# A change to a kernel

A Trainium2 kernel in Tile. Each change is traced through the code before it is run; then its result is given, and at the end why.

## The inputs

From the reference program:

~~~python
D_MODEL = 1024
BATCH = 1
SEQ = 512
DEPTH = 1
CHUNK = 64
POOL_WIDTH = 1024
POOL_WINDOWS = (2, 4, 8, 16)
POOL_GROUPS = len(POOL_WINDOWS)
POOL_GROUP_WIDTH = POOL_WIDTH // POOL_GROUPS
HGRN_WIDTH = 1024
HGRN_EXPAND = 128
HGRN_HEADS = HGRN_WIDTH // HGRN_EXPAND
HGRN_HEAD_V = HGRN_WIDTH // HGRN_HEADS
MIX_WIDTH = POOL_WIDTH + HGRN_WIDTH
IN_WIDTH = 2 * POOL_WIDTH + 4 * HGRN_WIDTH
EPS = 1e-6
GRID_W = 64
CTX_LEN = 256
D_MIX = D_MODEL
C_CONV = D_MIX // 2
CONV_K = 31
N_HEADS = 8
QK_NOPE = 64
QK_ROPE = 32
V_DIM = 64
Q_LORA = 384
KV_LORA = 256
D_FF = 2816
FFN_K = 3
Q_BLOCK = 128
ROPE_THETA = 10000.0
LN_EPS = 1e-5
ALPHA = (2 * DEPTH) ** 0.25
BETA = (8 * DEPTH) ** -0.25
D_IN = 2 * C_CONV + Q_LORA + KV_LORA + QK_ROPE
SOFTMAX_SCALE = (QK_NOPE + QK_ROPE) ** -0.5
_drawn_inputs = setup_inputs
def setup_inputs(seed=0):
    out = dict(first_inputs(seed))
    for name, value in second_inputs(seed + 1).items():
        if name != "x":
            out[name + "_2"] = value
    return out
def setup_inputs(seed=0):
    import zlib
    import numpy as np
    out = dict(_drawn_inputs(seed))
    spreads = {}
    factors = {'ada_b': 4.357,
     'pool_scale': 5.366,
     'hgrn_norm_w': 4.186,
     'norm_post_w': 3.524,
     'ctx_2': 7.958,
     'b_ada_2': 3.485,
     'conv_dw_b_2': 8.0,
     'conv_ln_g_2': 7.4,
     'conv_ln_b_2': 40.026,
     'q_norm_g_2': 8.0,
     'kv_norm_g_2': 8.0,
     'b_o_2': 5.389,
     'ln1_b_2': 2.683,
     'ffn_dw_b_2': 8.0,
     'b_down_2': 5.698,
     'ln2_b_2': 2.823}
    for name, (base, spread) in spreads.items():
        noise = np.random.default_rng([zlib.crc32(name.encode()), seed]).standard_normal(out[name].shape)
        drawn = base * np.exp(spread * noise) if base else spread * noise
        out[name] = __import__('jax').numpy.asarray(drawn.astype(out[name].dtype))
    for name, factor in factors.items():
        out[name] = (out[name] * factor).astype(out[name].dtype)
    return out
~~~

## The kernel

This version passes the check below. Parts that the changes do not touch are left out, as marked.

~~~python
import concourse.bass as bass
import concourse.tile as tile
from concourse import mybir
F32 = mybir.dt.float32
F32R = mybir.dt.float32r
U8 = mybir.dt.uint8
AF = mybir.ActivationFunctionType
ALU = mybir.AluOpType
AX = mybir.AxisListType
PSUM = bass.MemoryType.PSUM
S = 512
D = 1024
P = 128
KD = D // P
NT = S // P
HEADS = 8
CTX = 256
NCT = CTX // P
NKT = NCT + NT
QL = 384
KVL = 256
DFF = 2816
NFF = DFF // P
CONVK = 31
PADC = 16
VPW = 15 + S + 15
POOLW = (2, 4, 8, 16)
PADP = 16
EPS = 1e-6
# ... lines 30 to 38 stand in the diff
    _at[0] += n
    return _at[0]
for _n, _k in (("c", 8), ("c2", 8), ("cc", 8), ("npw", 8), ("ab", 24), ("lbp", 8), ("hnw", 1),
               ("psc", 8), ("b2", 48), ("cw", 4 * CONVK), ("cb", 4), ("clg", 4), ("clb", 4),
               ("qg", 3), ("kg", 2), ("l1g", 8), ("l1b", 8), ("fw", 3 * 2 * NFF), ("fb", 2 * NFF)):
    NCOL = _cols(_n, _k)
ROWS = ("ab_gate", "npost", "b2_g1", "b2_g2", "b_o", "l1g", "l1b", "b_down", "l2g", "l2b")
class Kern:
    def __init__(self, tc, a):
        self.tc, self.nc, self.a = tc, tc.nc, a
        self.items, self.emitted, self.subs, self.taken = [], 0, [], 0
        self.LA = 2
# ... lines 51 to 56 stand in the diff
        st = p.tile([P, 2048], F32, tag="st", bufs=2, name=f"st{self.emitted}")
        self.nc.sync.dma_start(st[:, :n], ap)
        return st
    def add_w(self, ap, sub, where="ring"):
        self.items.append(("w", ap, sub, where))
    def add_fn(self, *fns):
        self.items += [("fn", fn) for fn in fns]
    def emit_next(self):
# ... lines 65 to 70 left out
        _, ap, sub, where = it
        self.finish(3, self.age)
        st = self.stage(ap)
        self.emitted += 1
        pool, tag, bufs = self.slots[where]
# ... lines 76 to 83 stand in the diff
    def fns(self):
        while self.emitted < len(self.items) and self.items[self.emitted][0] == "fn":
            self.emit_next()
        self.finish()
    def w(self, la=None):
        self.ahead(1 + (self.LA if la is None else la))
        r = self.subs[self.taken]
        self.subs[self.taken] = None
        self.taken += 1
        return r
# ... lines 94 to 102 left out
    def pass_time(self, t):
        self.spent += t
        while self.spent >= self.period:
            self.spent -= self.period
            self.tick()
    def mm3(self, out, L, R, first, last):
        mm = self.nc.tensor.matmul
        mm(out, L[0], R[0], start=first, stop=False)
        mm(out, L[0], R[1], start=False, stop=False)
        mm(out, L[1], R[0], start=False, stop=last)
        self.pass_time(out.shape[-1] * (0.65 / 512))
    def ps(self, name):
        return self.p_ps.tile([P, 512], F32, tag="ps", name=name)
    def pz(self, name):
        return self.p_ps.tile([P, 512], F32, tag="z", name=name)
    def small(self, tag, name, n=1):
        return self.p_small.tile([P, n], F32, tag=tag, name=name)
    def col(self, name, i=0, n=1):
        o = COLS[name][0] + i
        return self.cols[:, o:o + n]
    def row(self, t, name, tag=None, bufs=1):
# ... lines 124 to 126 left out
        self.nc.sync.dma_start(t, self.a["rows"][i:i + 1, :].to_broadcast([P, D]))
        return t
# ... lines 129 to 134 stand in the diff
    def bn(self, name):
        return self.small("bn", f"bn_{name}", 18)
    def ln_scale(self, name, st, n):
        mv = self.small("mv", f"mv_{name}", 2)
# ... lines 139 to 145 left out
        self.nc.scalar.activation(dst, src, AF.Identity, bias=nm, scale=rs)
# ... lines 147 to 153 left out
        st = self.stage(ap).rearrange("p (k n) -> p k n", k=KD)
        acc = [self.p_small.tile([P, 256], F32, tag="acc", bufs=3, name=f"acc_{name}_{ci}") for ci in range(len(cvec))]
# ... lines 156 to 163 left out
        while u and (sum(x[0] for x in u) > keep or u[0][1] <= self.emitted - age):
            u.pop(0)[2]()
    def ada_cols(self, name, ap, cvec, use):
        n = len(cvec)
        def fn():
            self.finish(3 - n, 99)
            acc = self.ada_sum(name, ap, cvec)
            def end():
                pt = self.ps(f"pc_{name}")
                sm = self.small("pc", f"sum_{name}", 4)
                for ci in range(n):
                    for j in range(2):
                        i = j * n + ci
                        self.nc.tensor.transpose(pt[:, i * P:(i + 1) * P], acc[ci][:, j * P:(j + 1) * P], self.ident)
                        self.nc.scalar.activation(pt[:, i * P:(i + 1) * P], pt[:, i * P:(i + 1) * P], AF.Copy, accum_out=sm[:, i:i + 1])
                for ci in range(n):
# ... lines 180 to 186 stand in the diff
            st = self.stage(ap[h]).rearrange("p (k n) -> p k n", k=4)
# ... lines 188 to 204 stand in the diff
            self.finish(2, 99)
# ... lines 206 to 212 stand in the diff
    def build(self):
        tc, nc, a = self.tc, self.nc, self.a
        from contextlib import ExitStack
        def pool(name, stack, space=None, bufs=1):
            kw = {} if space is None else {"space": space}
            return stack.enter_context(tc.tile_pool(name=name, bufs=bufs, reuse_waits="tile", **kw))
        with ExitStack() as es:
# ... lines 220 to 226 left out
            with ExitStack() as s1:
                self.p_ps = pool("psA", s1, PSUM, 4)
                with ExitStack() as s2:
# ... lines 230 to 240 left out
                    self.p_f = pool("p1o", s2)
                    self.slots["hx"] = (self.p_f, "hx", 4)
                    cn = self.phase_wout()
                s3 = es.enter_context(ExitStack())
# ... lines 245 to 257 stand in the diff
                self.p_f = pool("p3", s4)
                self.slots["wx"] = (self.p_f, "wx", 8)
                up = self.phase_wo()
            self.p_f = pool("p4", es)
            self.phase_ffn(up)
    def constants(self):
        nc, a, pc = self.nc, self.a, self.p_const
        self.cols = pc.tile([P, NCOL], F32, name="cols")
# ... lines 266 to 273 stand in the diff
        self.rc = pc.tile([P, 4, 16], F32, name="rc")
        self.cosn = pc.tile([P, NT, 16], F32, name="cosn")
        self.sinn = pc.tile([P, NT, 16], F32, name="sinn")
        self.krs = pc.tile([P, NKT, 32], F32, name="krs")
        self.H = self.p_H.tile([P, KD, 2, S], F32R, name="H")
        self.g1 = self.p_H.tile([P, D], F32, name="g1")
        self.g2 = self.p_H.tile([P, D], F32, name="g2")
        self.scr = [[nc.dram_tensor(f"scr{i}_{m}", [P, D], F32, kind="Internal").ap() for m in range(NT)] for i in range(2)]
    def late_constants(self):
        nc, a = self.nc, self.a
        st = self.p_stage.tile([P, 2048], F32, tag="st", bufs=2, name="maskf")
        nc.sync.dma_start(st[:, :64 * MASKED], a["mask"])
        nc.gpsimd.tensor_copy(self.mask.rearrange("p l (c t) -> p l c t", c=NT),
                              st[:, :64 * MASKED].rearrange("p (l t) -> p l t", t=64)[:, :, None, :].to_broadcast([P, MASKED, NT, 64]))
        nc.sync.dma_start(self.rc, a["rc"])
        nc.sync.dma_start(self.cosn, a["cosn"])
        nc.sync.dma_start(self.sinn, a["sinn"])
    def schedule(self):
        nc, a, pc = self.nc, self.a, self.p_const
        A = self.A = pc.tile([P, 8], F32, name="A")
        B = self.B = pc.tile([P, 8], F32, name="B")
        self.A1 = pc.tile([P, 2, 16], F32, name="A1")
        self.A3 = pc.tile([P, 16], F32, name="A3")
        b1 = pc.tile([P, 8], F32, name="b1")
        b21 = pc.tile([P, 16], F32, name="b21")
        ts = nc.vector.tensor_scalar
        nc.vector.scalar_tensor_tensor(b1, self.col("ab", 8, 8), 1.0, self.col("npw", 0, 8), ALU.add, ALU.mult)
# ... lines 301 to 311 stand in the diff
                ts(self.A1[:, ci, k:k + 1], sc, b21[:, k:k + 1], None, ALU.add)
                ts(self.A1[:, ci, 8 + k:9 + k], sh, self.col("b2", k), None, ALU.add)
            return use
        def use_sc2(k):
            def use(ci, sc, sh):
                t = self.small("t2", f"t2_{k}", 2)
                ts(t[:, 0:1], sc, b21[:, 8 + k:9 + k], None, ALU.add)
                ts(t[:, 1:2], sh, self.col("b2", 24 + k), None, ALU.add)
                nc.vector.tensor_tensor(self.A3[:, k:k + 1], t[:, 0:1], self.col("l1g", k), ALU.mult)
                nc.vector.scalar_tensor_tensor(self.A3[:, 8 + k:9 + k], t[:, 0:1], self.col("l1b", k), t[:, 1:2], ALU.mult, ALU.add)
            return use
        def use_gate(j):
            def use(pt):
                g = self.gw[:, j * 256:(j + 1) * 256]
                nc.vector.tensor_tensor(g, pt, g, ALU.add)
                nc.vector.tensor_tensor(g, g, self.row_np[:, j * 256:(j + 1) * 256], ALU.mult)
            return use
        def use_g(which, j):
            def use(pt):
                g = (self.g1 if which == 1 else self.g2)[:, j * 256:(j + 1) * 256]
# ... lines 332 to 338 stand in the diff
        ads2 = [self.ada_cols(f"ads2_{k}", d2[8 + k], (8,), use_sc2(k)) for k in range(8)]
# ... lines 340 to 354 left out
        for j in range(8):
            self.add_w(a["w_out"][j], 1024, "ring" if j < 7 else "mix")
            if 1 <= j < 5:
                self.add_fn(adg[j - 1])
        self.add_w(a["w_kv2"][:, :1728], 864, "mix")
# ... lines 360 to 370 stand in the diff
    def schedule2(self):
        a = self.a
        for j in range(4):
            self.add_w(a["w_o"][j], 1024, "ring" if j < 3 else "wx")
# ... lines 375 to 382 left out
    def start(self):
        nc, a, pc, pf, H = self.nc, self.a, self.p_const, self.p_f, self.H
        self.cs = pc.tile([P, 24], F32, name="cs")
# ... lines 386 to 399 left out
        for m in range(NT):
            if m == 3:
                self.emit_next()
            t = pf.tile([P, D], F32, tag="x", bufs=4, name=f"x{m}")
# ... lines 404 to 410 stand in the diff
                sq = pf.tile([P, S], F32, tag="sq", name=f"sq{m}_{j}")
                nc.scalar.activation(sq, x[m][:, j * S:(j + 1) * S], AF.Square, accum_out=ssq[:, 2 * m + j:2 * m + j + 1])
        for m in range(NT):
            r = self.small("rs", f"rx{m}")
# ... lines 415 to 422 left out
        def take_x(n):
            for k in range(len(xT), n):
                t = pf.tile([P, S], F32, tag="xT", bufs=8, name=f"xTs{k}")
                nc.scalar.activation(t, pts[k], AF.Copy)
                xT.append(t)
# ... lines 428 to 438 stand in the diff
            take_x(KD)
            if j < 0:
                z6 = [(self.pz if i < 4 else self.ps)(f"z6_{i}") for i in range(6)]
# ... lines 442 to 450 left out
    def fh(self, name, n=S):
        return self.p_f.tile([P, PADP + S], F32, tag="fh", bufs=8, name=name)[:, :n]
    def kq(self, name):
        return self.p_f.tile([P, S], F32, tag="kq", bufs=4, name=name)
    def ztile(self, name, psum=None):
        w, H = self.w(), self.H
# ... lines 457 to 461 left out
        H = self.H
# ... lines 463 to 472 left out
        self.nc.scalar.activation(f, f, AF.Identity, bias=self.lb[:, h:h + 1], scale=self.oml[:, h:h + 1])
# ... lines 474 to 487 left out
            t = self.p_mix.tile([P, 1024], F32R, tag="mx", bufs=14, name=f"mix{i}")
# ... lines 489 to 492 left out
        nc, V = self.nc, self.Vm
        tt = nc.vector.tensor_tensor
        kr = self.kq(f"kr{h}")
        nc.scalar.activation(kr, f, AF.Copy, bias=1.0, scale=-1.0)
        qp = self.kq(f"qp{h}")
        tt(qp, q, f, ALU.mult)
        at = self.fh(f"at{h}")
# ... lines 500 to 550 left out
        st = self.fh(f"st{h}")
# ... lines 552 to 562 left out
        on = self.fh(f"on{h}")
# ... lines 564 to 569 left out
        pT = self.ps(f"pT{h}")
# ... lines 571 to 573 left out
        mx = self.fh(f"mx{h}")
# ... lines 575 to 577 left out
        nc, pf, H = self.nc, self.p_f, self.H
        V = self.Vm = [pf.tile([P, D], F32, tag="V", bufs=NT, name=f"V{m}") for m in range(NT)]
# ... lines 580 to 594 left out
        self.width, self.period = 2, 1.45
# ... lines 596 to 607 left out
    def pool_branch(self):
        nc, pf = self.nc, self.p_f
        self.row(self.g1, "b2_g1")
        L = PADP + S
        for g in range(4):
# ... lines 613 to 621 left out
            py = [self.ps(f"py{g}_{j}") for j in range(2)]
            wp = self.w()
            for k in range(2):
                src, w = up[k], 1
                while w < POOLW[g]:
                    s = self.fh(f"s{g}_{k}_{w}", L)
                    lo = 2 * w - 1 if 2 * w < PADP else PADP
                    nc.vector.tensor_tensor(s[:, lo:], src[:, lo:], src[:, lo - w:L - w], ALU.add)
                    src, w = s, 2 * w
                d = self.fh(f"d{g}_{k}")
# ... lines 632 to 641 stand in the diff
                self.put_mix(2 * g + j, mx)
    def to_H(self, name, ms, src, A, B, dst=None):
        nc = self.nc
        n = len(ms)
        tok = slice(ms[0] * P, (ms[-1] + 1) * P)
        nk = 4 // n
        for b in range(KD // nk):
            pt = self.ps(f"tH_{name}{ms[0]}_{b}")
            hf = self.p_f.tile([P, S], F32, tag="hf", bufs=2, name=f"hf_{name}{ms[0]}_{b}")
            for kk in range(nk):
                k = nk * b + kk
# ... lines 653 to 659 stand in the diff
                self.split(self.H[:, ks, 0, tok], self.H[:, ks, 1, tok], hf)
            else:
                for j in range(2):
                    t = dst[2 * b + j]
                    self.split(t[:, :, 0, tok], t[:, :, 1, tok], hf[:, 2 * j:2 * j + 2, :])
    def proj_N(self, name, lhs, nk, half0_done, tok_major, more, beside=None, cut=False):
        ns = nk // 2
        def part(pt, w, s, m, a=0, b=512):
# ... lines 668 to 686 left out
        for m, pt, a, b in right:
# ... lines 688 to 692 left out
    def phase_wout(self):
        nc, a, pf, H = self.nc, self.a, self.p_f, self.H
        tt, stt = nc.vector.tensor_tensor, nc.vector.scalar_tensor_tensor
# ... lines 696 to 701 stand in the diff
            nc.sync.dma_start(t, a["ctx"][i * P:(i + 1) * P, :])
# ... lines 703 to 716 left out
        def lhs(k, m):
            return [t[:, m * P:(m + 1) * P] for t in self.mix[korder[k]]]
# ... lines 719 to 724 left out
        for m, yr, _, _ in self.proj_N("wo1", lhs, 16, half0, 4, 3, beside):
# ... lines 726 to 742 left out
        wk = [self.w(0) for _ in range(3)]
        pc = [self.pz(f"ckc{i}") for i in range(NCT)]
        for i in range(NCT):
            for k in range(KD):
# ... lines 747 to 784 stand in the diff
            for k in range(2):
                self.mm3(pk, lhs(k, i), [t[:, k * 512:(k + 1) * 512] for t in wk], k == 0, k == 1)
# ... lines 787 to 810 stand in the diff
        tt(ts[1], x2, sin, ALU.mult)
        tt(ts[2], x2, cos, ALU.mult)
        tt(ts[3], x1, sin, ALU.mult)
        tt(x1, ts[0], ts[1], ALU.subtract)
        tt(x2, ts[2], ts[3], ALU.add)
    def gate(self, j, za, zg):
        nc, pf, p2 = self.nc, self.p_f, self.p_2
        vp = p2.tile([P, VPW], F32, tag="vp", bufs=4, name=f"vp{j}")
        nc.vector.memset(vp[:, 0:15], 0.0)
        nc.vector.memset(vp[:, 15 + S:], 0.0)
        sg = pf.tile([P, S], F32, tag="hf", bufs=2, name=f"usg{j}")
        nc.scalar.activation(sg, zg, AF.Sigmoid)
        nc.vector.tensor_tensor(vp[:, 15:15 + S], za, sg, ALU.mult)
        ca = p2.tile([P, S], F32, tag="ca", bufs=4, name=f"ca{j}")
        self.vp.append(vp)
        self.ca.append(ca)
        self.bg.append(self.conv(j, vp, ca))
    def conv(self, j, vp, ca):
        nc = self.nc
# ... lines 830 to 836 stand in the diff
        self.yn = []
        for m in range(NT):
            pt = self.ps(f"cvt{m}")
# ... lines 840 to 848 left out
    def conv_out(self, j, pt):
        for i in range(2):
            for m in range(NT):
                self.nc.tensor.transpose(pt[:, i * S + m * P:i * S + (m + 1) * P], self.yn[m][:, (j + i) * P:(j + i + 1) * P], self.ident)
        def end():
            for i in range(2):
                k = j + i
                self.nc.scalar.activation(self.ca[k], pt[:, i * S:(i + 1) * S], AF.Silu, bias=self.col("clb", k), scale=self.col("clg", k))
                self.split(self.H[:, k, 0, :], self.H[:, k, 1, :], self.ca[k])
# ... lines 858 to 885 stand in the diff
            for m in range(NT):
                for kk in range(2):
# ... lines 888 to 928 stand in the diff
                for g in range(2):
                    for k in ks:
# ... lines 931 to 1004 stand in the diff
        nc, a, pf, H = self.nc, self.a, self.p_f, self.H
# ... lines 1006 to 1014 left out
        z, st = {}, {}
# ... lines 1016 to 1025 left out
        def lhs(k, m):
            k = OUT_ORDER[k]
            return H[:, k, 0, m * P:(m + 1) * P], H[:, k, 1, m * P:(m + 1) * P]
# ... lines 1029 to 1033 left out
        for m, zr, _, _ in self.proj_N("wo2", lhs, 8, half0, 4, 2, beside):
# ... lines 1035 to 1048 left out
        nc, a, pf = self.nc, self.a, self.p_f
# ... lines 1050 to 1067 left out
        rows = self.p_stage.tile([P, 2048], F32, tag="st", bufs=2, name="res_rows")
# ... lines 1069 to 1074 left out
        z, st = [], []
# ... lines 1076 to 1089 left out
        def lhs(k, m):
            return act[k][:, 0, m * P:(m + 1) * P], act[k][:, 1, m * P:(m + 1) * P]
# ... lines 1092 to 1123 left out
def pack(i):
# ... lines 1125 to 1128 left out
    cw = i["conv_dw_w_2"][0].reshape(CONVK, 4, P).transpose(2, 1, 0).reshape(P, -1)
# ... lines 1130 to 1132 left out
    parts = [c(i["c"][0]), c(i["c_2"][0]), c(i["c_ctx_2"]), c(i["norm_pre_w"][0]), c(i["ada_b"][0]), c(i["hgrn_lower_bounds"][0]),
             c(i["hgrn_norm_w"][0]), c(i["pool_scale"][0]), c(i["b_ada_2"][0]), cw, c(i["conv_dw_b_2"][0]),
             c(i["conv_ln_g_2"][0]), c(i["conv_ln_b_2"][0]), c(i["q_norm_g_2"][0]), c(i["kv_norm_g_2"][0]),
             c(i["ln1_g_2"][0]), c(i["ln1_b_2"][0]), fw, fb]
# ... lines 1137 to 1155 left out
    last = [x for g in range(4) for x in (u(2 * g), u(2 * g + 1), gp(2 * g), gp(2 * g + 1))]
# ... lines 1157 to 1164 left out
    o["w_u2"] = _pairs(t2[[x for j in range(4) for x in (j, 4 + j)]])
# ... lines 1166 to 1172 stand in the diff
    o["w_up"] = _pairs(_tiles(i["w_up_2"][0])[inter])
    w = i["w_down_2"][0].reshape(NFF, P, 2, 512).transpose(2, 1, 0, 3)
# ... lines 1175 to 1178 left out
    mask = np.zeros((P, MASKED, 64), np.float32)
    for li, cc in enumerate(LEVELS[:MASKED]):
        for col in range(64):
# ... lines 1182 to 1205 left out
~~~

## The check

Each version is built for the chip and then run in the instruction-level simulator with its race detector on. The run must end, and the outputs must be finite and agree with the reference within bounds. A version can fail by a data race, a semaphore race, a deadlock, NaN or inf, wrong values, a read of memory that it has not written, or a refusal by the build. The simulator fills memory that was never written with NaN and refuses most reads of bytes that still belong to an earlier tile. Tile gives a tile its slot at its first write; tiles of one tag take their slots in the order in which the code first writes them, while other ready work may be reordered; a deadlock over slots is found when the kernel is built.

## Change 1, to the kernel above

~~~diff
--- before.py
+++ after.py
@@ -30,9 +30,10 @@
 LN_EPS = 1e-5
 ALPHA = float(2.0 ** 0.25)
 SM_SCALE = float(96.0 ** -0.5)
-OUT_ORDER = (4, 5, 6, 7, 0, 1, 2, 3)
+OUT_ORDER = (4, 5, 6, 7, 2, 3, 0, 1)
 LEVELS = (1, 2, 4, 8, 16, 32, 64)
 MASKED = 5
+NACT = {1: 2, 2: 1}
 COLS = {}
 def _cols(name, n, _at=[0]):
     COLS[name] = (_at[0], n)
@@ -51,6 +52,7 @@
         self.bg, self.turn, self.width = [], 0, 1
         self.spent, self.period = 0.0, 1.3
         self.slots, self.unfinished, self.age = {}, [], 99
+        self.later = None
     def stage(self, ap):
         n = ap.shape[-1]
         p = self.stages[self.emitted % len(self.stages)]
@@ -76,8 +78,12 @@
         for j in range(ap.shape[-1] // sub):
             hi = pool.tile([P, 1024], F32R, tag=tag, bufs=bufs, name=f"wh{i}_{j}")
             lo = pool.tile([P, 1024], F32R, tag=tag, bufs=bufs, name=f"wl{i}_{j}")
-            self.split(hi[:, :sub], lo[:, :sub], st[:, j * sub:(j + 1) * sub])
             self.subs.append((hi, lo))
+            fn = lambda hi=hi, lo=lo, j=j: self.split(hi[:, :sub], lo[:, :sub], st[:, j * sub:(j + 1) * sub])
+            if self.later is None or j == 0:
+                fn()
+            else:
+                self.later.append(fn)
     def ahead(self, n):
         while len(self.subs) < self.taken + n and self.emitted < len(self.items):
             self.emit_next()
@@ -129,6 +135,9 @@
     def split(self, hi, lo, src):
         self.nc.scalar.activation(hi, src, AF.Copy)
         self.nc.vector.tensor_tensor(lo, src, hi.bitcast(F32), ALU.subtract)
+    def split_scaled(self, hi, lo, src, scale):
+        self.nc.scalar.activation(hi, src, AF.Copy, scale=scale)
+        self.nc.vector.scalar_tensor_tensor(lo, src, scale, hi.bitcast(F32), ALU.mult, ALU.subtract)
     def rstd(self, out, ssq, scale, eps, n=1):
         self.nc.vector.tensor_scalar(out, ssq, scale, eps, ALU.mult, ALU.add)
         self.nc.gpsimd.tensor_tensor(out, out, self.mhalf[:, :n], ALU.pow)
@@ -180,7 +189,7 @@
                     use(ci, sm[:, ci:ci + 1], sm[:, n + ci:n + ci + 1])
             self.unfinished.append((n, self.emitted, end))
         return fn
-    def ada_pair(self, name, ap, use):
+    def ada_pair(self, name, ap, use, parts=1):
         nc = self.nc
         state = {}
         def half(h):
@@ -188,17 +197,21 @@
             if h == 0:
                 state["acc"] = self.p_f.tile([P, 512], F32, tag="accp", bufs=2, name=f"acc_{name}")
             acc = state["acc"]
-            for kk in range(4):
-                k = 4 * h + kk
-                if k == 0:
-                    nc.vector.tensor_scalar(acc, st[:, kk, :], self.cs[:, k:k + 1], None, ALU.mult)
-                else:
-                    nc.vector.scalar_tensor_tensor(acc, st[:, kk, :], self.cs[:, k:k + 1], acc, ALU.mult, ALU.add)
-        def end():
-            pt = self.ps(f"pc_{name}")
-            for j in range(4):
-                nc.tensor.matmul(pt[:, j:j + 1], state["acc"][:, j * P:(j + 1) * P], self.ones[:, 0:1], start=True, stop=True)
-            use(pt)
+            w = 512 // parts if h else 512
+            for c in range(0, 512, w):
+                for kk in range(4):
+                    k = 4 * h + kk
+                    if k == 0:
+                        nc.vector.tensor_scalar(acc[:, c:c + w], st[:, kk, c:c + w], self.cs[:, k:k + 1], None, ALU.mult)
+                    else:
+                        nc.vector.scalar_tensor_tensor(acc[:, c:c + w], st[:, kk, c:c + w], self.cs[:, k:k + 1], acc[:, c:c + w], ALU.mult, ALU.add)
+        def end(i):
+            if i == 0:
+                state["pt"] = self.ps(f"pc_{name}")
+            pt = state["pt"]
+            for j in (2 * i, 2 * i + 1):
+                nc.tensor.matmul(pt[:, j:j + 1], state["acc"][:, j * P:(j + 1) * P], self.ones, start=True, stop=True)
+            use(i, pt[:, 2 * i:2 * i + 1], pt[:, 2 * i + 1:2 * i + 2])
         return [lambda: half(0), lambda: half(1)], end
     def ada_row(self, name, ap, cv, use):
         def fn():
@@ -206,7 +219,11 @@
             acc, = self.ada_sum(name, ap, (cv,))
             def end():
                 pt = self.ps(f"pb_{name}")
-                self.nc.tensor.matmul(pt[:, :256], self.ones, acc, start=True, stop=True)
+                hi = self.p_small.tile([P, 256], F32R, tag="acch", bufs=1, name=f"acch_{name}")
+                lo = acc.bitcast(F32R)
+                self.split(hi, lo, acc)
+                self.nc.tensor.matmul(pt[:, :256], self.ones_r, hi, start=True, stop=False)
+                self.nc.tensor.matmul(pt[:, :256], self.ones_r, lo, start=False, stop=True)
                 use(pt[:, :256])
             self.unfinished.append((1, self.emitted, end))
         return fn
@@ -245,13 +262,13 @@
                 self.p_2 = pool("p2", s3)
                 with ExitStack() as s4:
                     self.p_f = pool("p2i", s4)
-                    q3 = self.phase2_in(cn)
+                    qs = self.phase2_in(cn)
             with ExitStack() as s1:
-                self.p_ps = pool("psB", s1, PSUM, 2)
+                self.p_ps = pool("psB", s1, PSUM, 1)
                 self.p_ps2 = pool("psB2", s1, PSUM, 3)
                 with ExitStack() as s4:
                     self.p_f = pool("p2a", s4)
-                    self.attention(*q3)
+                    self.attention(*qs)
             s3.close()
             self.p_ps = pool("psC", es, PSUM, 4)
             with ExitStack() as s4:
@@ -266,8 +283,10 @@
         nc.sync.dma_start(self.cols, a["cols"])
         self.ident = pc.tile([P, P], F32, name="ident")
         nc.sync.dma_start(self.ident, a["ident"])
-        self.ones = pc.tile([P, P], F32, name="ones")
+        self.ones = pc.tile([P, 1], F32, name="ones")
         nc.vector.memset(self.ones, 1.0)
+        self.ones_r = pc.tile([P, P], F32R, name="ones_r")
+        nc.scalar.activation(self.ones_r, self.ident, AF.Identity, bias=self.ones, scale=0.0)
         self.mhalf = pc.tile([P, 4], F32, name="mhalf")
         nc.vector.memset(self.mhalf, -0.5)
         self.mask = pc.tile([P, MASKED, 256], U8, name="mask")
@@ -301,11 +320,14 @@
         ts(b21[:, 0:8], self.col("b2", 8, 8), 1.0, None, ALU.add)
         ts(b21[:, 8:16], self.col("b2", 32, 8), 1.0, None, ALU.add)
         def use_ada1(j):
-            def use(pt):
-                for i in range(2):
-                    k = 2 * j + i
-                    nc.scalar.activation(A[:, k:k + 1], pt[:, 2 * i:2 * i + 1], AF.Identity, bias=b1[:, k:k + 1], scale=self.col("npw", k))
-                    nc.scalar.activation(B[:, k:k + 1], pt[:, 2 * i + 1:2 * i + 2], AF.Identity, bias=self.col("ab", k))
+            def use(i, sc, sh):
+                k = 2 * j + i
+                if j == 0:
+                    nc.vector.scalar_tensor_tensor(A[:, k:k + 1], sc, self.col("npw", k), b1[:, k:k + 1], ALU.mult, ALU.add)
+                    nc.vector.tensor_tensor(B[:, k:k + 1], sh, self.col("ab", k), ALU.add)
+                    return
+                nc.scalar.activation(A[:, k:k + 1], sc, AF.Identity, bias=b1[:, k:k + 1], scale=self.col("npw", k))
+                nc.scalar.activation(B[:, k:k + 1], sh, AF.Identity, bias=self.col("ab", k))
             return use
         def use_sc1(k):
             def use(ci, sc, sh):
@@ -332,7 +354,7 @@
                 nc.vector.tensor_tensor(g, pt, g, ALU.add)
             return use
         d1, d2 = a["ada1"], a["ada2"]
-        ad1 = [self.ada_pair(f"ad1_{j}", a["ada1p"][2 * j:2 * j + 2], use_ada1(j)) for j in range(4)]
+        ad1 = [self.ada_pair(f"ad1_{j}", a["ada1p"][2 * j:2 * j + 2], use_ada1(j), 1 if j else 2) for j in range(4)]
         self.ad1_end = [x[1] for x in ad1]
         adg = [self.ada_row(f"adg_{j}", d1[j], 0, use_gate(j)) for j in range(4)]
         ads1 = [self.ada_cols(f"ads1_{k}", d2[k], (8, 16), use_sc1(k)) for k in range(8)]
@@ -360,11 +382,11 @@
         self.add_w(a["w_kv2"][:, 1728:], 576)
         self.add_w(a["w_u2"][0], 1024)
         self.add_w(a["w_u2"][1], 1024)
-        self.add_w(a["w_ukv"], 1024)
         for j in range(2):
             self.add_w(a["w_cq2"][j], 768)
         for j in range(2, 4):
             self.add_w(a["w_u2"][j], 1024)
+        self.add_w(a["w_ukv"], 1024)
         self.add_w(a["w_uq"][:, 0:1536], 768)
         self.add_w(a["w_uq"][:, 1536:2304], 768)
         self.adg2 = adg2
@@ -404,7 +426,9 @@
             nc.sync.dma_start(t, a["x"][m * P:(m + 1) * P, :])
             x.append(t)
         self.emit_next()
+        self.later = []
         self.emit_next()
+        late, self.later = self.later, None
         ssq = pc.tile([P, 8], F32, name="ssq")
         for m in range(NT):
             for j in range(2):
@@ -428,11 +452,14 @@
         for j in range(-1, 4):
             if j < 3:
                 take_x(2)
-                self.ad1_end[j + 1]()
                 for k in (2 * j + 2, 2 * j + 3):
+                    self.ad1_end[j + 1](k % 2)
                     hf = pf.tile([P, S], F32, tag="hf", bufs=2, name=f"hf{k}")
                     nc.scalar.activation(hf, xT[k], AF.Identity, bias=self.B[:, k:k + 1], scale=self.A[:, k:k + 1])
                     self.split(H[:, k, 0, :], H[:, k, 1, :], hf)
+                    for fn in late:
+                        fn()
+                    late = []
             if j < 2:
                 for _ in range(3):
                     self.emit_next()
@@ -632,10 +659,10 @@
                 nc.vector.scalar_tensor_tensor(d, src[:, PADP:], 1.0 / w, up[k][:, PADP:], ALU.mult, ALU.subtract)
                 nc.vector.tensor_tensor(d[:, 0:16], src[:, PADP:PADP + 16], self.rc[:, g, :], ALU.mult)
                 nc.vector.tensor_tensor(d[:, 0:16], d[:, 0:16], up[k][:, PADP:PADP + 16], ALU.subtract)
-                dr = pf.tile([P, 2, S], F32R, tag="dr", name=f"dr{g}_{k}")
-                self.split(dr[:, 0, :], dr[:, 1, :], d)
+                dr = [pf.tile([P, S], F32R, tag="dr", name=f"dr{g}_{k}"), d.bitcast(F32R)]
+                self.split(*dr, d)
                 for j in range(2):
-                    self.mm3(py[j], [t[:, k * 256 + j * P:k * 256 + (j + 1) * P] for t in wp], (dr[:, 0, :], dr[:, 1, :]), k == 0, k == 1)
+                    self.mm3(py[j], [t[:, k * 256 + j * P:k * 256 + (j + 1) * P] for t in wp], dr, k == 0, k == 1)
             for j in range(2):
                 mx = self.fh(f"mxp{g}_{j}")
                 nc.vector.scalar_tensor_tensor(mx, py[j], self.col("psc", 2 * g + j), sg[j], ALU.mult, ALU.mult)
@@ -653,7 +680,10 @@
                 js = slice(kk * n * P, (kk + 1) * n * P)
                 for i in range(n):
                     nc.tensor.transpose(pt[:, (kk * n + i) * P:(kk * n + i + 1) * P], src[i][:, k * P:(k + 1) * P], self.ident)
-                nc.scalar.activation(hf[:, js], pt[:, js], AF.Identity, bias=B[:, k:k + 1], scale=A[:, k:k + 1])
+                if kk < NACT[n]:
+                    nc.scalar.activation(hf[:, js], pt[:, js], AF.Identity, bias=B[:, k:k + 1], scale=A[:, k:k + 1])
+                else:
+                    nc.vector.tensor_scalar(hf[:, js], pt[:, js], A[:, k:k + 1], B[:, k:k + 1], ALU.mult, ALU.add)
             hf = hf.rearrange("p (k t) -> p k t", k=nk)
             if dst is None:
                 ks = slice(nk * b, nk * (b + 1))
@@ -696,6 +726,8 @@
         gw = self.gw = pf.tile([P, D], F32, tag="gw", name="gw")
         self.row(gw, "ab_gate")
         self.row_np = self.row(pf, "npost", "rown")
+        g = self.g2.bitcast(F32R)
+        self.ckc = [[g[:, (2 * k + s) * CTX:(2 * k + s + 1) * CTX] for k in range(2)] for s in range(2)]
         hc = [pf.tile([P, 2, 2, CTX], F32R, tag="hx", bufs=4, name=f"hc{k}") for k in range(4)]
         for i in range(NCT):
             t = pf.tile([P, D], F32, tag="cx", bufs=2, name=f"cx{i}")
@@ -747,38 +779,45 @@
                 self.mm3(pc[i][:, :288], [hc[k // 2][:, k % 2, p, i * P:(i + 1) * P] for p in range(2)],
                          [t[:, k % 3 * 288:k % 3 * 288 + 288] for t in wk[k // 3]], k == 0, k == KD - 1)
         T([2])
-        cn = [self.kv_norm("c", i, pc[i], i) for i in range(NCT)]
+        cc = pf.tile([P, NCT, KVL], F32, tag="ck", name="cc")
+        for i in range(NCT):
+            self.kv_norm("c", i, pc[i], i, cc[:, i, :])
+        cn = self.p_stage.tile([P, 2048], F32, tag="st", bufs=2, name="cn").rearrange("p (n c) -> p n c", c=KVL)
         def latent(m):
             pt = self.pz(f"ckl{m}")
             for k in range(KD):
                 self.mm3(pt[:, :288], (H[:, k, 0, m * P:(m + 1) * P], H[:, k, 1, m * P:(m + 1) * P]),
                          [t[:, k % 3 * 288:k % 3 * 288 + 288] for t in wk[k // 3]], k == 0, k == KD - 1)
-            cn.append(self.kv_norm("l", m, pt, NCT + m))
+            self.kv_norm("l", m, pt, NCT + m, cn[:, m, :])
         latent(0)
         T([3])
         latent(1)
-        self.kv_T("c", cn[:2], [self.g2[:, k * CTX:(k + 1) * CTX] for k in range(2)])
+        self.kv_T("c", [cc[:, i, :] for i in range(NCT)], *self.ckc)
         latent(2)
         latent(3)
-        return cn[2:]
-    def kv_norm(self, name, i, pt, at):
+        return [cn[:, m, :] for m in range(NT)]
+    def kv_norm(self, name, i, pt, at, out):
         nc = self.nc
         ss = self.small("rs", f"ssk{name}{i}")
-        t = self.p_f.tile([P, KVL], F32, tag="ck", bufs=4, name=f"cn{name}{i}")
+        t = out
         nc.scalar.activation(t, pt[:, :256], AF.Square, accum_out=ss)
         self.rstd(ss, ss, 1.0 / KVL, LN_EPS)
         nc.scalar.activation(t, pt[:, :256], AF.Copy, scale=ss)
         nc.vector.tensor_copy(self.krs[:, at, :], pt[:, 256:288])
-        return t
-    def kv_T(self, name, cn, out):
+    def kv_T(self, name, cn, hi, lo):
         for k in range(2):
             pT = self.ps(f"ckT{name}{k}")
             for i, t in enumerate(cn):
                 self.nc.tensor.transpose(pT[:, i * P:(i + 1) * P], t[:, k * P:(k + 1) * P], self.ident)
-            self.nc.scalar.activation(out[k], pT[:, :len(cn) * P], AF.Copy, scale=self.col("kg", k))
+            self.split_scaled(hi[k], lo[k], pT[:, :len(cn) * P], self.col("kg", k))
     def kv_proj(self, lhs):
         nc, pf = self.nc, self.p_f
-        wk, wv = self.w(0), self.w()
+        wv, wk = self.w(0), self.w()
+        for i in range(NKT):
+            pv = self.pz(f"pv{i}")
+            for k in range(2):
+                self.mm3(pv, lhs(k, i), [t[:, k * 512:(k + 1) * 512] for t in wv], k == 0, k == 1)
+            nc.scalar.activation(self.V[i], pv, AF.Copy)
         pend = None
         for i in range(NKT):
             pk = self.pz(f"pkk{i}")
@@ -787,24 +826,26 @@
             kn = pf.tile([P, HEADS, 96], F32, tag="kn", bufs=2, name=f"kn{i}")
             nc.scalar.activation(kn[:, :, 0:64], pk.rearrange("p (h d) -> p h d", h=HEADS), AF.Copy)
             nc.gpsimd.tensor_copy(kn[:, :, 64:96], self.krs[:, i:i + 1, :].to_broadcast([P, HEADS, 32]))
-            pv = self.pz(f"pv{i}")
-            for k in range(2):
-                self.mm3(pv, lhs(k, i), [t[:, k * 512:(k + 1) * 512] for t in wv], k == 0, k == 1)
-            nc.scalar.activation(self.V[i], pv, AF.Copy)
             if pend is not None:
                 self.heads_T(*pend)
-            pend = (f"k{i}", kn, self.KT, i)
+            pend = (f"k{i}", kn, self.KT, self.KTlo, i)
         return pend
-    def heads_T(self, name, src, dst, c):
+    def heads_T(self, name, src, hi, lo, c):
         nc = self.nc
         for g in range(2):
             pt = self.ps(f"hT_{name}_{g}")
             for h in range(4):
                 nc.tensor.transpose(pt[:96, h * P:(h + 1) * P], src[:, 4 * g + h, :], self.ident)
-            o = dst[:96, 4 * g:4 * g + 4, c * P:(c + 1) * P]
-            nc.scalar.activation(o, pt[:96, :].rearrange("p (h t) -> p h t", h=4), AF.Copy)
-    def rope(self, name, v, cos, sin, shape):
-        ts = [self.p_f.tile([P] + shape, F32, tag="rp", bufs=4, name=f"rp{name}{i}") for i in range(4)]
+            at = (slice(0, 96), slice(4 * g, 4 * g + 4), slice(c * P, (c + 1) * P))
+            self.split(hi[at], lo[at], pt[:96, :].rearrange("p (h t) -> p h t", h=4))
+    def q_T(self, m, qn):
+        t = self.p_2.tile([P, 2, HEADS, P], F32R, tag="QT", bufs=2, name=f"QT{m}")
+        self.QT[m] = [t[:, s] for s in range(2)]
+        self.heads_T(f"q{m}", qn, *self.QT[m], 0)
+    def rope(self, name, v, cos, sin, shape, tmp=None):
+        r, c = shape
+        t = (self.p_f.tile([P, 4 * r * c], F32, tag="rp", name=f"rp{name}") if tmp is None else tmp).rearrange("p (i r c) -> p i r c", i=4, r=r)
+        ts = [t[:, i] for i in range(4)]
         x1, x2 = v[:, :, 0:16], v[:, :, 16:32]
         tt = self.nc.gpsimd.tensor_tensor
         tt(ts[0], x1, cos, ALU.mult)
@@ -830,7 +871,7 @@
         o = j * CONVK
         nc.scalar.activation(ca, vp[:, 0:S], AF.Identity, bias=self.col("cb", j), scale=self.col("cw", o))
         for t in range(1, CONVK):
-            nc.vector.scalar_tensor_tensor(ca, vp[:, t:t + S], self.col("cw", o + t), ca, ALU.mult, ALU.add)
+            (nc.gpsimd if j % 2 else nc.vector).scalar_tensor_tensor(ca, vp[:, t:t + S], self.col("cw", o + t), ca, ALU.mult, ALU.add)
             yield
     def conv_rows(self):
         nc = self.nc
@@ -858,28 +899,20 @@
         return end
     def phase2_in(self, cn):
         nc, a, pf, H, p2 = self.nc, self.a, self.p_f, self.H, self.p_2
-        self.width, self.period, self.spent = 1, 0.85, 0.0
-        self.KT = p2.tile([P, HEADS, NKT * P], F32, tag="KT", name="KT")
-        self.V = [p2.tile([P, 512], F32, tag="V", bufs=NKT, name=f"Vk{i}") for i in range(NKT)]
-        self.QT = p2.tile([P, HEADS, S], F32, tag="QT", name="QT")
+        self.width, self.period, self.spent = 2, 0.8, 0.0
+        Hf = H.rearrange("p k s t -> p (k s t)")
+        self.KT = p2.tile([P, HEADS, NKT * P], F32R, tag="KT", name="KT")
+        self.V = [p2.tile([P, 512], F32, tag="V", bufs=NKT, name=f"V{i}") for i in range(NKT)]
+        self.KTlo = Hf[:, 2048:].rearrange("p (h t) -> p h t", h=HEADS)
+        self.QT = {}
         self.ca, self.vp = [], []
         za = self.ztile("ua0")
         self.gate(0, za, self.ztile("ug0"))
         za = self.ztile("ua1")
-        ckc = pf.tile([P, 2, 512], F32R, tag="ckc", name="ckc")
-        self.split(ckc[:, 0, :], ckc[:, 1, :], self.g2[:, :512])
         ckl = [pf.tile([P, 2, S], F32R, tag="ckl", bufs=2, name=f"cklT{k}") for k in range(2)]
-        tf = [pf.tile([P, S], F32, tag="hf", bufs=2, name=f"ckf{k}") for k in range(2)]
-        self.kv_T("l", cn, tf)
-        for k in range(2):
-            self.split(ckl[k][:, 0, :], ckl[k][:, 1, :], tf[k])
+        self.kv_T("l", cn, *[[t[:, s, :] for t in ckl] for s in range(2)])
         self.rope("k", self.krs[:, NCT:, :], self.cosn, self.sinn, [NT, 16])
         self.gate(1, za, self.ztile("ug1"))
-        def lhs(k, i):
-            if i < NCT:
-                return [ckc[:, s, k * CTX + i * P:k * CTX + (i + 1) * P] for s in range(2)]
-            return [ckl[k][:, s, (i - NCT) * P:(i - NCT + 1) * P] for s in range(2)]
-        pend = self.kv_proj(lhs)
         pts = [self.pz(f"cq{m}") for m in range(NT)]
         for s in range(4):
             w = self.w()
@@ -888,41 +921,44 @@
                     k = 2 * s + kk
                     self.mm3(pts[m][:, :QL], (H[:, k, 0, m * P:(m + 1) * P], H[:, k, 1, m * P:(m + 1) * P]),
                              [t[:, kk * QL:(kk + 1) * QL] for t in w], k == 0, k == KD - 1)
-            if s == 0:
-                self.heads_T(*pend)
         cq = []
         for m in range(NT):
             ss = self.small("rs", f"ssq{m}")
-            t = pf.tile([P, QL], F32, tag="cn", bufs=4, name=f"cqn{m}")
+            if m % 2 == 0:
+                cn = p2.tile([P, 2, QL], F32, tag="qn", bufs=4, name=f"cqn{m}")
+            t = cn[:, m % 2, :]
             nc.scalar.activation(t, pts[m][:, :QL], AF.Square, accum_out=ss)
             self.rstd(ss, ss, 1.0 / QL, LN_EPS)
             nc.scalar.activation(t, pts[m][:, :QL], AF.Copy, scale=ss)
             cq.append(t)
         za = self.ztile("ua2", self.ps)
+        c3 = p2.tile([P, 3, 2, P], F32R, tag="qn", bufs=4, name="cq3")
         cqT = []
-        cq3 = p2.tile([P, 3, 2, P], F32R, name="cq3")
         for k in range(3):
             pT = self.ps(f"cqT{k}")
             for m in range(NT):
                 nc.tensor.transpose(pT[:, m * P:(m + 1) * P], cq[m][:, k * P:(k + 1) * P], self.ident)
-            tf = pf.tile([P, S], F32, tag="hf", bufs=2, name=f"cqf{k}")
-            nc.scalar.activation(tf, pT, AF.Copy, scale=self.col("qg", k))
-            t = pf.tile([P, 2, 384], F32R, tag="cqT", bufs=3, name=f"cqTs{k}")
-            self.split(t[:, 0, :], t[:, 1, :], tf[:, :384])
-            self.split(cq3[:, k, 0, :], cq3[:, k, 1, :], tf[:, 384:])
+            t = pf.tile([P, 2, 384], F32R, tag="cqT", bufs=3, name=f"cqT{k}")
+            self.split_scaled(t[:, 0, :], t[:, 1, :], pT[:, :384], self.col("qg", k))
+            self.split_scaled(c3[:, k, 0, :], c3[:, k, 1, :], pT[:, 384:], self.col("qg", k))
             cqT.append(t)
         self.gate(2, za, self.ztile("ug2"))
         za = self.ztile("ua3")
         self.gate(3, za, self.ztile("ug3"))
         self.bg.append(self.conv_rows())
+        def lhs(k, i):
+            if i < NCT:
+                return [self.ckc[s][k][:, i * P:(i + 1) * P] for s in range(2)]
+            return [ckl[k][:, s, (i - NCT) * P:(i - NCT + 1) * P] for s in range(2)]
+        pend = self.kv_proj(lhs)
         wq = [self.w(0) for _ in range(3)]
-        n = self.queries([0, 1], [[(t[:, 0, m * P:(m + 1) * P], t[:, 1, m * P:(m + 1) * P]) for t in cqT] for m in range(2)], wq, self.pz, pf)
-        last, = self.queries([2], [[(t[:, 0, 2 * P:3 * P], t[:, 1, 2 * P:3 * P]) for t in cqT]], wq, self.pz, p2)
-        for x in n:
-            self.heads_T(*x)
-        pend = last
-        return pend, [(cq3[:, k, 0, :], cq3[:, k, 1, :]) for k in range(3)], wq
-    def queries(self, ms, cq, wq, psum, pool):
+        parts = [[(t[:, 0, m * P:(m + 1) * P], t[:, 1, m * P:(m + 1) * P]) for t in cqT] for m in range(3)]
+        qs = self.queries([0, 1], parts[:2], wq, self.pz)
+        self.heads_T(*pend)
+        qs += self.queries([2], parts[2:], wq, self.pz)
+        self.q_T(0, qs[0])
+        return qs[1:], [(c3[:, k, 0, :], c3[:, k, 1, :]) for k in range(3)], wq
+    def queries(self, ms, cq, wq, psum, tmp=None):
         pq = {(m, g): psum(f"pq{m}_{g}") for m in ms for g in range(2)}
         for ks in ((0, 1), (2,)):
             for i, m in enumerate(ms):
@@ -931,74 +967,89 @@
                         self.mm3(pq[m, g][:, :384], cq[i][k], [t[:, g * 384:(g + 1) * 384] for t in wq[k]], k == 0, k == 2)
         out = []
         for m in ms:
-            qn = pool.tile([P, HEADS, 96], F32, tag="kn", bufs=2 if m < 2 else 1, name=f"qn{m}")
+            qn = self.p_2.tile([P, HEADS, 96], F32, tag="qn", bufs=4, name=f"qn{m}")
             for g in range(2):
                 self.nc.scalar.activation(qn[:, 4 * g:4 * g + 4, :], pq[m, g][:, :384].rearrange("p (h d) -> p h d", h=4), AF.Copy)
             self.rope(f"q{m}", qn[:, :, 64:96], self.cosn[:, m:m + 1, :].to_broadcast([P, HEADS, 16]),
-                      self.sinn[:, m:m + 1, :].to_broadcast([P, HEADS, 16]), [HEADS, 16])
-            out.append((f"q{m}", qn, self.QT, m))
+                      self.sinn[:, m:m + 1, :].to_broadcast([P, HEADS, 16]), [HEADS, 16], tmp)
+            out.append(qn)
         return out
-    def attention(self, q2, *q3):
+    def attention(self, qs, c3, wq):
         nc, a, pf, H = self.nc, self.a, self.p_f, self.H
+        self.period = 1.3
         self.row(self.g2, "b2_g2")
         self.schedule2()
-        def scores(h, i):
-            s = self.p_ps2.tile([P, 1024], F32, tag="ps2", name=f"s{h}_{i}")[:, :768]
-            q = self.QT[:96, h, i * P:(i + 1) * P]
-            nc.tensor.matmul(s[:, 0:512], q, self.KT[:96, h, 0:512], start=True, stop=True)
-            nc.tensor.matmul(s[:, 512:768], q, self.KT[:96, h, 512:768], start=True, stop=True)
-            sm = self.small("sm", f"sm{h}_{i}", 4)
-            nc.vector.tensor_reduce(sm[:, 0:1], s, AX.X, ALU.max)
-            nc.vector.tensor_scalar(sm[:, 1:2], sm[:, 0:1], -SM_SCALE, None, ALU.mult)
-            p = pf.tile([P, 768], F32, tag="p", bufs=4, name=f"p{h}_{i}")
-            nc.scalar.activation(p, s, AF.Exp, bias=sm[:, 1:2], scale=SM_SCALE, accum_out=sm[:, 2:3])
-            nc.vector.reciprocal(sm[:, 3:4], sm[:, 2:3])
-            nc.vector.tensor_scalar(p, p, sm[:, 3:4], None, ALU.mult)
+        sums = {}
+        def scores(i, h):
+            s = self.p_ps2.tile([P, 1024], F32, tag="ps2", name=f"s{i}_{h}")[:, :768]
+            q = [t[:96, h, :] for t in self.QT[i]]
+            for a, b in ((0, 512), (512, 768)):
+                self.mm3(s[:, a:b], q, (self.KT[:96, h, a:b], self.KTlo[:96, h, a:b]), True, True)
+            if h == 0:
+                sums[i] = self.small("sum", f"sum{i}", HEADS)
+            mx = self.small("sm", f"sm{i}_{h}", 2)
+            nc.vector.tensor_reduce(mx[:, 0:1], s, AX.X, ALU.max)
+            nc.vector.tensor_scalar(mx[:, 1:2], mx[:, 0:1], -SM_SCALE, None, ALU.mult)
+            p = pf.tile([P, 768], F32, tag="p", bufs=4, name=f"p{i}_{h}")
+            nc.scalar.activation(p, s, AF.Exp, bias=mx[:, 1:2], scale=SM_SCALE, accum_out=sums[i][:, h:h + 1])
             return p
-        def probs_T(h, i, p, pT):
-            t = self.p_ps2.tile([P, 1024], F32, tag="ps2", name=f"t{h}_{i}")[:, :768]
+        def probs_T(i, h, p):
+            t = self.p_ps2.tile([P, 1024], F32, tag="ps2", name=f"t{i}_{h}")[:, :768]
             for c in range(NKT):
                 nc.tensor.transpose(t[:, c * P:(c + 1) * P], p[:, c * P:(c + 1) * P], self.ident)
-            nc.scalar.activation(pT[:, :, i * P:(i + 1) * P], t.rearrange("p (c q) -> p c q", c=NKT), AF.Copy)
-        ot = {}
-        def pv(h, pT):
-            o = self.ps(f"o{h}")
+            pT = pf.tile([P, 768], F32, tag="pT", bufs=3, name=f"pT{i}_{h}")
+            nc.scalar.activation(pT, t, AF.Copy)
+            return pT
+        o = {}
+        def pv(i, h, pT):
+            if h == 0:
+                o[i] = self.p_ps.tile([P, 512], F32, tag="o", bufs=1, name=f"o{i}")
             for c in range(NKT):
-                nc.tensor.matmul(o[:64, :], self.V[c][:, h * 64:(h + 1) * 64], pT[:, c, :], start=c == 0, stop=c == NKT - 1)
-            j = h // 2
-            if h % 2 == 0:
-                ot[j] = pf.tile([P, S], F32, tag="ot", bufs=2, name=f"ot{j}")
-            nc.scalar.activation(ot[j][(h % 2) * 64:(h % 2) * 64 + 64, :], o[:64, :], AF.Copy)
-            if h % 2 == 1:
-                self.split(H[:, 4 + j, 0, :], H[:, 4 + j, 1, :], ot[j])
-        todo = [(h, i) for h in range(HEADS) for i in range(NT)]
-        ps, pT = {}, {}
-        LAG = 2
-        late, ends = [q2], []
-        for n in range(len(todo) + LAG):
-            if n < len(todo):
+                hs = slice(h * 64, (h + 1) * 64)
+                nc.tensor.matmul(o[i][:, hs], pT[:, c * P:(c + 1) * P], self.V[c][:, hs], start=c == 0, stop=c == NKT - 1)
+        def normed(i):
+            r = self.small("r8", f"r{i}", HEADS)
+            nc.vector.reciprocal(r, sums[i])
+            on = pf.tile([P, 512], F32, tag="on", bufs=4, name=f"on{i}")
+            nc.vector.tensor_tensor(on.rearrange("p (h d) -> p h d", h=HEADS), o.pop(i).rearrange("p (h d) -> p h d", h=HEADS),
+                                    r[:, :, None].to_broadcast([P, HEADS, 64]), ALU.mult)
+            return on
+        def out_T(i, on):
+            t = self.ps(f"oT{i}")
+            for j in range(4):
+                nc.tensor.transpose(t[:, j * P:(j + 1) * P], on[:, j * P:(j + 1) * P], self.ident)
+            self.split(H[:, 4:8, 0, i * P:(i + 1) * P], H[:, 4:8, 1, i * P:(i + 1) * P], t.rearrange("p (j t) -> p j t", j=4))
+        todo = [(i, h) for i in range(NT) for h in range(HEADS)]
+        N, L1, L2 = len(todo), 2, 3
+        ps, pT, on, ends = {}, {}, {}, []
+        for n in range(N + L2):
+            if n < N:
                 ps[n] = scores(*todo[n])
-                self.pass_time(1.3)
+                i, h = todo[n]
                 if n == 1:
-                    self.heads_T(*late.pop())
-                    late += self.queries([NT - 1], [q3[0]], q3[1], self.ps, self.p_2)
+                    t = self.p_ps2.tile([P, 1024], F32, tag="ps2", name="pq3")
+                    qs += self.queries([NT - 1], [c3], wq, lambda name: t[:, int(name[-1]) * 512:][:, :512],
+                                       pf.tile([P, 512], F32, tag="on", bufs=4, name="rpq3"))
+                if h == 4 and i < NT - 1:
+                    self.q_T(i + 1, qs[i])
             else:
                 self.drain()
-            m = n - LAG
+                for i in ((0,), (1, 2), ())[n - N]:
+                    out_T(i, on.pop(i))
+                if n < N + 2:
+                    ends.append(self.conv_out(2 - 2 * len(ends), self.p_ps2.tile([P, 1024], F32, tag="ps2", name=f"cvb{n}")))
+            m = n - L1
+            if 0 <= m < N:
+                pT[m] = probs_T(*todo[m], ps.pop(m))
+                self.pass_time(0.65)
+            m = n - L2
             if m >= 0:
-                h, i = todo[m]
-                if i == 0:
-                    pT[h] = pf.tile([P, NKT, S], F32, tag="pT", bufs=2, name=f"pT{h}")
-                probs_T(h, i, ps.pop(m), pT[h])
-                self.pass_time(0.65)
-                if i == 0 and h > 0:
-                    pv(h - 1, pT[h - 1])
-                    self.pass_time(5.2)
-            if n == 2:
-                self.heads_T(*late.pop())
-            if n >= len(todo):
-                ends.append(self.conv_out(2 * len(ends), self.p_ps2.tile([P, 1024], F32, tag="ps2", name=f"cvb{n}")))
-        pv(HEADS - 1, pT[HEADS - 1])
+                i, h = todo[m]
+                pv(i, h, pT.pop(m))
+                self.pass_time(1.28)
+                if h == HEADS - 1:
+                    on[i] = normed(i)
+        out_T(NT - 1, on.pop(NT - 1))
         for end in ends:
             end()
     def phase_wo(self):
@@ -1166,7 +1217,7 @@
     o["w_cq2"] = _rows(w2[:, 1024:1024 + QL])
     o["w_kv2"] = _rows(w2[:, 1024 + QL:], KD)[0]
     uk = i["w_ukv_2"][0].reshape(KVL, HEADS, 2, 64).transpose(0, 2, 1, 3).reshape(2, P, 2, 512)
-    o["w_ukv"] = uk.transpose(1, 2, 0, 3).reshape(P, 2048)
+    o["w_ukv"] = uk[:, :, ::-1].transpose(1, 2, 0, 3).reshape(P, 2048)
     o["w_uq"] = i["w_uq_2"][0].reshape(3, P, 768).transpose(1, 0, 2).reshape(P, 2304)
     w = i["w_o_2"][0].reshape(KD, P, D)[list(OUT_ORDER)].reshape(D, D)
     o["w_o"] = cat([_rows(w[:, :512]), _rows(w[:, 512:])])
~~~

### Trace

1. Hunks in order.
   - `OUT_ORDER` is permuted, and `NACT` and `self.later` are new.
   - `emit_next` can defer the split of later sub-blocks, and `split_scaled` is new.
   - `ada_pair` gets `parts` and a two-part `end(i)`.
   - `ada_row` uses an F32R hi/lo pair and `ones_r`; `ones` shrinks to [P,1].
   - PSUM pool `psB` goes from 2 buffers to 1, with a new tag "o".
   - `w_ukv` moves after `w_u2[3]`, and its two halves are swapped in `pack`.
   - The pool branch splits in place.
   - `to_H` evacuates partly on VectorE.
   - `g2` is viewed as `ckc`, and `cn` lies in a stage slot.
   - K and V projections are separated.
   - `KTlo` lies in H, and Q is split per token tile.
   - Odd convolutions move to GpSimd.
   - `phase2_in` sets `self.width` from 1 to 2.
   - The attention loop is reordered to token-major with late normalisation.

2. Deferred split. `self.later = []` surrounds a single `emit_next`. Its j=1 split runs after the first `self.split(H[:, k, ...])`, and the next `emit_next` comes after that k loop. Neither the stage slot nor the hi/lo slots are overtaken, and the z6 tiles that would use the weights are created after it.

3. `ada_pair` with two parts. For h=1, w=256: c=0 and c=256 cover all 512 columns. `end(0)` multiplies j=0,1 and `end(1)` multiplies j=2,3. The second part's `start=True` clears the bank's written-bits, not its data, and each column is one complete matmul. `use` gets columns 2i and 2i+1, as before.

4. Ones. `activation(self.ones_r, self.ident, AF.Identity, bias=self.ones, scale=0.0)` gives 0·ident+1=1 after the ident DMA and the memset. In `ada_row`, `split(hi, lo, acc)` reads acc on ScalarE, then VectorE writes acc−hi over acc elementwise. The sum of the two matmuls restores the value. Other users of `self.ones` may be in omitted lines; nothing printed needs the old width.

5. Views. `ckc` uses (2k+s)·256, so blocks 0, 1, 2, 3 fill exactly 1024 columns of `g2`. `self.row(self.g2, "b2_g2")` overwrites it only in attention, after `kv_proj`. `Hf[:, 2048:]` is 8192−2048=6144=8·768 elements, which is H rows k=2 to 7. Are those rows still wanted as activations? The last reader is `ztile("ug3")`, before `kv_proj`. The next overwriters are `out_T` and `conv_out`. `out_T(0)` is written at n=32, after `scores` 31, and the convolution `end` calls come last. Every K-low read precedes them in program order, so Tile orders the pairs.

6. Weight order. Consumption is ua0, ug0, ua1, ug1, four cq subs, ua2, ug2, ua3, ug3, then `wv, wk = self.w(0), self.w()`, then three wq. The additions follow that sequence. `uk[:, :, ::-1]` puts V first, agreeing with the unpacking.

7. The "qn" tag. First writes are cqn0, cqn2, cq3, qn0, qn1, qn2, qn3 over 4 slots, each 768 words. cqn0 and cqn2 are free once the cq transposes end. qn3 follows the matmuls that read c3, and qn0 is already transposed. "QT" with two slots: QT1 at n=4, QT2 at n=12 (QT0 last read at n=7), QT3 at n=20. The indices `qs[0]`, `qs[1]`, `qs[2]` are q1, q2, q3. No cycle here.

8. PSUM in attention. Tag ps takes 1 bank, "o" 1, and ps2 3×2=6, total 8. `mm3` on 0:512 and 512:768 stays inside a bank each. In `pv` the heads' groups run one after another in the o bank, so clearing bits harms no open group. At the tail cvb32, t, cvb33, t need at most three ps2 slots. `out_T` indices (0), (1,2), then 3 all find their `on`. `sums[i+1]` starts at n=8i+8 while `normed(i)` is at n=8i+10; this needs two "sum" slots, and the small pool's count is not printed.

9. `cn` takes one "st" slot until `kv_T("l")`, and the stage traffic meanwhile has the other slot, each tile being released by its split. GpSimd's `scalar_tensor_tensor` has SBUF operands only (vp, cols, ca), so the PSUM ban is not touched. Whether the build accepts that op there the Trainium skill does not say.

10. Background order. `phase2_in` changes `self.width, self.period, self.spent = 1, 0.85, 0.0` to `2, 0.8, 0.0`. The list is conv0, conv1, conv2, conv3, conv_rows. With width 1 each one finished before the next began. Does `conv_rows` still come after every tap with width 2? The body of `tick` is left out; the fields `turn` and `width` suggest a rotation over the first `width` generators.

11. Run by hand on that reading. `conv` does one tap per resumption, 30 in all.
   - A 512-wide ztile passes 8·0.65=5.2, about 6.5 ticks.
   - conv0 has ua1 and ug1 alone, 13 taps.
   - The cq block is 32·0.4875=15.6, about 19 ticks; with ua2 and ug2 there are about 32 shared ticks. conv0 is near 29 and conv1 near 16.
   - During ua3 and ug3 conv0 ends, conv1 reaches about 22 and conv2 about 5.
   - Then conv3 and conv_rows are appended. conv1 needs about 8 more, which takes conv2 to about 14.
   - conv2 and conv3 then alternate; when conv2 ends, conv3 has about 16 of 30 taps.

12. The active pair becomes conv3 and conv_rows. The printed head of `conv_rows` is `self.yn = []`, then `pt = self.ps(f"cvt{m}")`; no wait for other generators stands before it. Its rows are read from the `ca` tiles to be normalised and transposed by `conv_out`. Tile orders accesses by the order in which they are traced, so the m=0 transpose of ca[3] would precede about 14 taps. That is no race and no unwritten memory; it is a finite partial sum. Advancing both generators on each tick gives the same stagger, conv3 behind conv2 by the ua3/ug3 time. Only a guard in the omitted lines would prevent this.

13. A related risk is `psB` with one "ps" slot. If `conv_rows` yielded between writing and reading `cvt`, a `heads_T` between them could form a slot cycle. Those lines are not printed either.

14. Weighing. The space, slots and weight order traced hold. The strongest fault is the widened background window, letting `conv_rows` read ca[3] before its taps are complete. The first expected symptom is finite outputs with a wrong convolution branch. A slot deadlock and a refusal of the GpSimd op rank lower. The forecast is wrong values, with doubt because `tick` and the body of `conv_rows` are unseen.

Verdict before the run: it gives wrong values (chance of passing: 45 in 100).

### Result

The version was refused by the build.

~~~text
ValueError: I-4924: Engine Pool is invalid for TensorScalarPtr instruction. Must be DVE. A scalar_tensor_tensor runs only on the Vector engine (DVE), and the compiler refuses the program. Use nc.vector.scalar_tensor_tensor
  line 119, in mm3: self.pass_time(out.shape[-1] * (0.65 / 512))
  line 113, in pass_time: self.tick()
  line 104, in tick: if next(g, self) is self:
  line 874, in conv: (nc.gpsimd if j % 2 else nc.vector).scalar_tensor_tensor(ca, vp[:, t:t + S], self.col("cw", o + t), ca, ALU.mult, ALU.add)
~~~

## Why change 1 failed

Another version passed the same check. Against the failing version (the hunks that bear on the fault; 9 others are left out):

~~~diff
--- before.py
+++ after.py
@@ -871,7 +871,7 @@
         o = j * CONVK
         nc.scalar.activation(ca, vp[:, 0:S], AF.Identity, bias=self.col("cb", j), scale=self.col("cw", o))
         for t in range(1, CONVK):
-            (nc.gpsimd if j % 2 else nc.vector).scalar_tensor_tensor(ca, vp[:, t:t + S], self.col("cw", o + t), ca, ALU.mult, ALU.add)
+            nc.vector.scalar_tensor_tensor(ca, vp[:, t:t + S], self.col("cw", o + t), ca, ALU.mult, ALU.add)
             yield
     def conv_rows(self):
         nc = self.nc
@@ -899,7 +899,7 @@
         return end
     def phase2_in(self, cn):
         nc, a, pf, H, p2 = self.nc, self.a, self.p_f, self.H, self.p_2
-        self.width, self.period, self.spent = 2, 0.8, 0.0
+        self.width, self.period, self.spent = 1, 1.0, 0.0
         Hf = H.rearrange("p k s t -> p (k s t)")
         self.KT = p2.tile([P, HEADS, NKT * P], F32R, tag="KT", name="KT")
         self.V = [p2.tile([P, 512], F32, tag="V", bufs=NKT, name=f"V{i}") for i in range(NKT)]
~~~

The message names the line: `(nc.gpsimd if j % 2 else nc.vector).scalar_tensor_tensor(ca, vp[:, t:t + S], self.col("cw", o + t), ca, ALU.mult, ALU.add)`. `conv` is a generator, so nothing is built when `self.bg.append(self.conv(j, vp, ca))` runs. Later a matmul's `pass_time` calls `tick`, which advances the generator.

For j = 0 and 2, `j % 2` is 0 and the taps go to the Vector engine. For j = 1 and 3 they go to Pool. The first resumption of an odd generator (likely j = 1, which `gate` appends first) emits its opening `activation` and then the tap t = 1. That tap is a TensorScalarPtr instruction on Pool, and the build stops there with I-4924.

The deciding rule comes from the message: a `scalar_tensor_tensor` runs only on the Vector engine. Operand placement, shapes and ordering play no part.

The repair writes `nc.vector.scalar_tensor_tensor(...)` for every j. This cures the refusal, since the same multiply-add is issued on the engine that has it. In the passing kernel before the change the same line already said `nc.vector`, and that choice of engine protected it.

On a chip. The build refuses this version, so no program exists and nothing reaches a chip.

The trace in hindsight. Step 9 stopped short. It reached `(nc.gpsimd if j % 2 else nc.vector).scalar_tensor_tensor`, showed that the operands lie in SBUF, and left open whether Pool has the operation. Step 14 then ranked a refusal below an ordering worry.

The memory rule and the engine rule are separate tests, and only the first was made. The printed code gave a hint: every other `scalar_tensor_tensor` is called on `nc.vector`, while compute calls on `nc.gpsimd` are only `tensor_tensor` and `tensor_copy`. That is a hint, not proof. A refusal would also come first in any case, because it precedes every value.

Steps 10 to 12 assumed how `tick` rotates and where `conv_rows` yields, and step 14 made wrong values the forecast from them. Their arithmetic holds on one advance per tick: 32 · 0.4875 = 15.6, or 19.5 ticks of 0.8. The staleness itself is not run. The passing version sets `self.width, self.period, self.spent = 1, 1.0, 0.0`, so it does not have that widened window; this does not show that width 2 was faulty.

To carry over. When a change moves an instruction to another engine, check that this engine has that exact instruction, apart from whether it can reach the operands' memory. For `scalar_tensor_tensor` the message allows only the Vector engine.
